# Transformer block: windowed and compressed attention, gated mixing, convolutional feed-forward

A Trainium2 kernel in Tile, and a series of changes to it. Each change is traced through the code, then its result is given.

The kernel normalises four 128-row tiles of `x`, transposes them through the tensor engine, and projects them with weights that mostly stream through the rings `raw` and `hl`. Most fp32 matmul operands are split into a high half copied by the scalar engine and a low half from a subtraction, and `three` sums three matmuls into a PSUM bank. A table of position biases is written to the DRAM tile `gdr` and read back with a shift per partition into `TA` and `TB`. Two attention mixes, their gates, an output projection and a gated feed-forward with a three-tap convolution follow, in reused 8 KiB slots. The recorded accesses to each tile order the engines and DMAs, and a slot passes on when every access to its earlier tile is done.

## The inputs

The reference program's inputs, by name, type and shape:

~~~text
x: float32 [1, 512, 1024]
norm_mix: float32 [1, 1024]
w_in: float32 [1, 1024, 4120]
attn_sinks: float32 [1, 8]
cmp_pos_k: float32 [1, 32, 64]
cmp_w1_k: float32 [1, 2048, 256]
cmp_w2_k: float32 [1, 256, 64]
cmp_pos_v: float32 [1, 32, 64]
cmp_w1_v: float32 [1, 2048, 256]
cmp_w2_v: float32 [1, 256, 64]
w_up_a: float32 [1, 512, 1024]
w_up_b: float32 [1, 512, 1024]
w_out: float32 [1, 1024, 1024]
norm_ffn: float32 [1, 1024]
w_ffn_in: float32 [1, 1024, 5632]
conv_w: float32 [1, 3, 5632]
conv_b: float32 [1, 5632]
w_ffn_out: float32 [1, 2816, 1024]
rel_bias_table: float32 [32, 16]
norm_final: float32 [1024]
~~~

## The kernel

This version passes the check below.

~~~python
import numpy as np
import concourse.bass as bass
import concourse.tile as tile
from concourse import mybir
from concourse.masks import make_identity
F32 = mybir.dt.float32
F32R = mybir.dt.float32r
AF = mybir.ActivationFunctionType
ALU = mybir.AluOpType
PSUM = bass.MemoryType.PSUM
P = 128
S = 512
D = 1024
NT = 4
KD = D // P
FF = 2816
NF = FF // P
EPS = 1e-6
HUGE = 3.0e38
COPIES = 32
POOLQ = lambda n: n[:2] in ('ga', 'gb', 'qb', 'ks', 'kw')
RAW = 3
BLK = {}
for _n, _c in [("kc", 1280), ("vc", 1408), ("ka", 512), ("qa0", 0), ("qa1", 128), ("qa2", 256), ("qa3", 384),
               ("ksl", 1536), ("kw", 1792), ("qb0", 768), ("qb1", 896), ("qb2", 1024), ("qb3", 1152)]:
    BLK[_n] = (len(BLK), _c)
for _i in range(8):
    BLK[f"ga{_i}"] = (len(BLK), 2072 + 128 * _i)
for _i in range(8):
    BLK[f"gb{_i}"] = (len(BLK), 3096 + 128 * _i)
NV = 408
ZW = 640
ZA = 384
def hybrid(tc, x, wv, wblk, w1, w2, wua, wub, wout, wfi, wfo, nmix, nffn, nfin, sinks, par, table, onehot, out, dbg=None):
    nc = tc.nc
    V, A, G, T = nc.vector, nc.scalar, nc.gpsimd, nc.tensor
    def bc(ap, n):
        return bass.AP(tensor=ap.tensor, offset=ap.offset, ap=[[0, P], [1, n]])
    import contextlib
    es = contextlib.ExitStack()
    with es:
        C = es.enter_context(tc.tile_pool(name="const", bufs=1))
        SL = es.enter_context(tc.tile_pool(name="slots", bufs=1))
        WR = es.enter_context(tc.tile_pool(name="wring", bufs=3))
        SM = es.enter_context(tc.tile_pool(name="small", bufs=4))
        ea = contextlib.ExitStack()
        AT = ea.enter_context(tc.tile_pool(name="attn", bufs=2))
        PS = es.enter_context(tc.tile_pool(name="psum", bufs=2, space=PSUM))
        DR = es.enter_context(tc.tile_pool(name="scratch", bufs=1, space=bass.MemoryType.DRAM))
        def slot(i, shape, dt, name):
            return SL.tile(shape, dt, tag=f"s{i}", name=name)
        def bank(tag, name):
            return PS.tile([P, 512], F32, tag=tag, name=name)
        f = lambda t: t.bitcast(F32)
        def split(hi, lo, src, eng=None):
            A.copy(hi, src)
            (eng or V).tensor_tensor(lo, src, f(hi), op=ALU.subtract)
        def weight(src, name, eng=None):
            raw = WR.tile([P, 1024], F32, tag="raw", name=f"raw_{name}", bufs=RAW)
            nc.sync.dma_start(raw, src)
            hl = WR.tile([P, 2, 1024], F32R, tag="hl", name=f"hl_{name}", bufs=3)
            split(hl[:, 0], hl[:, 1], raw, eng)
            return hl
        def three(ps, wh, wl, xh, xl, start, stop):
            T.matmul(ps, wh, xh, start=start, stop=False)
            T.matmul(ps, wh, xl, start=False, stop=False)
            T.matmul(ps, wl, xh, start=False, stop=stop)
        xt = [None] * NT
        x01 = slot(4, [P, 2, D], F32, "x01")
        x23 = slot(5, [P, 2, D], F32, "x23")
        for t in range(NT):
            xt[t] = (x01, x23)[t // 2][:, t % 2]
        nc.sync.dma_start(xt[0], x[0:P])
        gam = slot(6, [P, D], F32, "gam")
        nc.scalar.dma_start(gam, bc(nmix, D))
        wvr = [slot(7 + h, [P, 4, NV], F32, f"wvr{h}") for h in range(2)]
        wvh = [slot(9 + h, [P, 4, NV], F32R, f"wvh{h}") for h in range(2)]
        wvl = [slot(11 + h, [P, 4, NV], F32R, f"wvl{h}") for h in range(2)]
        nc.sync.dma_start(wvr[0], wv[0])
        nc.sync.dma_start(xt[1], x[P : 2 * P])
        nc.sync.dma_start(wvr[1], wv[1])
        for t in range(2, NT):
            nc.sync.dma_start(xt[t], x[t * P : (t + 1) * P])
        ident = C.tile([P, P], F32, name="ident")
        make_identity(nc, ident)
        prm = C.tile([P, par.shape[1]], F32, name="prm")
        nc.scalar.dma_start(prm, par)
        cw = lambda tap, blk: prm[:, tap * 44 + blk : tap * 44 + blk + 1]
        cb = lambda blk: prm[:, 132 + blk : 133 + blk]
        pos = [prm[:, 176:192], prm[:, 192:208]]
        valid0 = prm[:, 208:209]
        nsink = C.tile([P, 8], F32, name="nsink")
        nc.scalar.dma_start(nsink, bc(sinks, 8))
        V.tensor_scalar(nsink, nsink, -1.0, None, op0=ALU.mult)
        def rstd_of(ssq, name):
            r = SM.tile([P, 1], F32, tag="rstd", name=f"rstd_{name}")
            V.tensor_scalar(r, ssq, 1.0 / D, EPS, op0=ALU.mult, op1=ALU.add)
            G.tensor_tensor(r, r, mhalf, op=ALU.pow)
            return r
        mhalf = C.tile([P, 1], F32, name="mhalf")
        V.memset(mhalf, -0.5)
        def transposed(h, dsth, dstl, t, name):
            for kh in range(2):
                pt = bank("pt", f"tp_{name}_{t}_{kh}")
                for k in range(4):
                    T.transpose(pt[:, k * P : (k + 1) * P], h[:, (4 * kh + k) * P : (4 * kh + k + 1) * P], ident)
                pv = pt.rearrange("p (k q) -> p k q", k=4)
                split(dsth[kh][:, :, t * P : (t + 1) * P], dstl[kh][:, :, t * P : (t + 1) * P], pv)
        xTh = [slot(h, [P, 4, S], F32R, f"xTh{h}") for h in range(2)]
        xTl = [slot(2 + h, [P, 4, S], F32R, f"xTl{h}") for h in range(2)]
        for t in range(NT):
            ssq = SM.tile([P, 1], F32, tag="ssq", name=f"ssq{t}")
            junk = slot(14 + t % 2, [P, D], F32, f"junk{t}")
            A.activation(junk, xt[t], AF.Square, accum_out=ssq)
            r = rstd_of(ssq, f"n1_{t}")
            V.scalar_tensor_tensor(xt[t], xt[t], r, gam, op0=ALU.mult, op1=ALU.mult)
            transposed(xt[t], xTh, xTl, t, "x")
            if t == 0:
                for h in range(2):
                    split(wvh[h], wvl[h], wvr[h])
        xh = lambda k: xTh[k // 4][:, k % 4]
        xl = lambda k: xTl[k // 4][:, k % 4]
        VA = C.tile([P, NT, 2, P], F32R, name="VA")
        VB = slot(13, [P, NT, 4, P], F32R, "VB")
        gate = C.tile([P, NT, 3, 8], F32, name="gate")
        for t in range(NT):
            ps = bank("mm", f"v{t}")
            sl = slice(t * P, (t + 1) * P)
            for k in range(KD):
                h, kk = k // 4, k % 4
                T.matmul(ps[:, :NV], xh(k)[:, sl], wvh[h][:, kk], start=(k == 0), stop=False)
                T.matmul(ps[:, :NV], xh(k)[:, sl], wvl[h][:, kk], start=False, stop=False)
                T.matmul(ps[:, :NV], xl(k)[:, sl], wvh[h][:, kk], start=False, stop=(k == KD - 1))
            pv = ps[:, 0:384].rearrange("p (n d) -> p n d", d=64)
            split(VA[:, t, :, 0:64], VA[:, t, :, 64:128], pv[:, 0:2])
            split(VB[:, t, :, 0:64], VB[:, t, :, 64:128], pv[:, 2:6])
            eg = SM.tile([P, 24], F32, tag="eg", name=f"eg{t}")
            A.activation(eg, ps[:, 384:408], AF.Exp, scale=-1.0)
            V.tensor_scalar(eg, eg, 1.0, None, op0=ALU.add)
            V.reciprocal(gate[:, t].rearrange("p a h -> p h a"), eg.rearrange("p (h a) -> p h a", a=3))
        V.tensor_scalar(gate[:, 0, 0], gate[:, 0, 0], valid0, None, op0=ALU.mult)
        def proj(name, tag="mm"):
            hl = weight(wblk[BLK[name][0]], name, G if POOLQ(name) else None)
            ps = bank(tag, f"p_{name}")
            for k in range(KD):
                sl = slice(k * P, (k + 1) * P)
                three(ps, hl[:, 0, sl], hl[:, 1, sl], xh(k), xl(k), k == 0, k == KD - 1)
            return ps
        w2r = C.tile([P, 2, 2, 2, 64], F32, name="w2r")
        for i in range(2):
            for c in range(2):
                nc.scalar.dma_start(w2r[:, i, :, c], w2[i].rearrange("(k p) d -> p k d", p=P))
        KC = C.tile([P, 2, 2, 32], F32R, name="KC")
        VC = C.tile([32, 2, P], F32R, name="VC")
        NC = 31
        G.memset(f(KC)[:, :, :, NC:], 0.0)
        for i, nm in enumerate(("kc", "vc")):
            ps = proj(nm)
            s3 = ((14, 15, 8), (10, 11, 12))[i]
            X = slot(s3[0], [P, 16, 62], F32, f"X{i}")
            Xh = slot(s3[1], [P, 16, 66], F32R, f"Xh{i}")
            Xl = slot(s3[2], [P, 16, 66], F32R, f"Xl{i}")
            G.memset(f(Xh)[:, :, 62:66], 0.0)
            G.memset(f(Xl)[:, :, 62:66], 0.0)
            for g in range(2):
                src = ps[64 * g : 64 * g + 64].rearrange("p (c s) -> p s c", s=16)
                for lp in range(2):
                    for jh in range(2):
                        V.tensor_tensor(
                            X[64 * lp : 64 * lp + 64, 8 * jh : 8 * jh + 8, 31 * g : 31 * g + 31],
                            src[:, lp::2, jh : jh + NC],
                            pos[i][64 * lp : 64 * lp + 64, 8 * jh : 8 * jh + 8, None].to_broadcast([64, 8, NC]),
                            op=ALU.add,
                        )
            split(Xh[:, :, 0:62], Xl[:, :, 0:62], X)
            ph = bank("sc", f"h1_{i}")
            for b in range(4):
                hl = weight(w1[i, b], f"w1_{i}_{b}").rearrange("p l (j n) -> p l j n", j=4)
                for jj in range(4):
                    j = 4 * b + jj
                    T.matmul(ph[:66, :256], Xh[:, j], hl[:, 0, jj], start=(j == 0), stop=False)
                    T.matmul(ph[:66, :256], Xl[:, j], hl[:, 0, jj], start=False, stop=False)
                    T.matmul(ph[:66, :256], Xh[:, j], hl[:, 1, jj], start=False, stop=(j == 15))
            hp = ph[:62, :256]
            u = AT.tile([62, 256], F32, tag="P", name=f"u{i}", bufs=6)
            th = AT.tile([62, 256], F32, tag="P", name=f"th{i}", bufs=6)
            A.activation(u, hp, AF.Square)
            V.tensor_scalar(u, u, 0.044715, 1.0, op0=ALU.mult, op1=ALU.add)
            V.tensor_tensor(u, u, hp, op=ALU.mult)
            A.activation(th, u, AF.Tanh, scale=0.7978845608028654)
            V.scalar_tensor_tensor(th, th, 1.0, hp, op0=ALU.add, op1=ALU.mult)
            pt = bank("pt", f"hT{i}")
            for k in range(2):
                T.transpose(pt[:, 64 * k : 64 * k + 62], th[:, k * P : (k + 1) * P], ident[:62, :62])
            hT = AT.tile([P, 2, 62], F32, tag="hT", name=f"hT_{i}")
            A.mul(hT, pt[:, :128].rearrange("p (k c) -> p k c", k=2)[:, :, :62], 0.5)
            if i == 0:
                pk = bank("sc", "kcmp")
                for k in range(2):
                    T.matmul(pk[:, :62], w2r[:, 0, k].rearrange("p c d -> p (c d)"), hT[:, k], start=(k == 0), stop=(k == 1))
                pv = pk[:, :62].rearrange("p (g c) -> p g c", g=2)
                split(KC[:, :, 0, :NC], KC[:, :, 1, :NC], pv)
            else:
                pk = bank("sc", "vcmp")
                for g in range(2):
                    for k in range(2):
                        T.matmul(pk[:NC, 64 * g : 64 * g + 64], hT[:, k, 31 * g : 31 * g + 31], w2r[:, 1, k, 0], start=(k == 0), stop=(k == 1))
                pv = pk[:NC, :128].rearrange("p (g d) -> p g d", g=2)
                split(VC[:NC, :, 0:64], VC[:NC, :, 64:128], pv)
        tab = C.tile([33, 16], F32, name="tab")
        G.memset(tab, 1.0)
        nc.scalar.dma_start(tab[:32], table)
        oh = slot(14, [33, ZA + ZW], F32, "oh")
        nc.scalar.dma_start(oh, onehot)
        gsb = slot(15, [8, ZA + ZW], F32, "gsb")
        gdr = DR.tile([COPIES, 8, ZA + ZW], F32, name="gdr")
        for c0, c1, h0 in ((0, ZA, 0), (ZA, ZA + 512, 8), (ZA + 512, ZA + ZW, 8)):
            pg = bank("sc", f"pg{c0}")
            T.matmul(pg[:8, : c1 - c0], tab[:, h0 : h0 + 8], oh[:, c0:c1], start=True, stop=True)
            A.copy(gsb[:, c0:c1], pg[:8, : c1 - c0])
        nc.scalar.dma_start(gdr.rearrange("c h z -> h c z"), gsb[:, None, :].to_broadcast([8, COPIES, ZA + ZW]))
        gd = gdr[:, :, :]
        def toeplitz(dst, h0, nh, col, n):
            w = ZA + ZW
            for p0 in range(0, P, COPIES):
                nc.scalar.dma_start(
                    dst[p0 : p0 + COPIES],
                    bass.AP(tensor=gd.tensor, offset=gd.offset + h0 * w + col + 127 - p0,
                            ap=[[8 * w - 1, COPIES], [w, nh], [1, n]]),
                )
        def keys(ps, tile_):
            for g in range(2):
                src = ps[64 * g : 64 * g + 64]
                hi, lo = tile_[:, g, 0], tile_[:, g, 1]
                A.copy(hi[0:64], src)
                A.copy(hi[64:128], src)
                V.tensor_tensor(lo[0:64], src, f(hi)[0:64], op=ALU.subtract)
                V.tensor_tensor(lo[64:128], src, f(hi)[0:64], op=ALU.subtract)
        def queries(ps, tile_, r0):
            for c in range(2):
                a, b = slice(64 * c, 64 * c + 64), slice(64 - 64 * c, 128 - 64 * c)
                hi = tile_[a, r0 + c]
                A.mul(hi, ps[a], -0.125)
                V.scalar_tensor_tensor(tile_[b, r0 + c], ps[a], -0.125, f(hi), op0=ALU.mult, op1=ALU.subtract)
        KA = slot(6, [P, 2, 2, S], F32R, "KA")
        keys(proj("ka"), KA)
        TA = slot(10, [P, 8, 256], F32, "TA")
        toeplitz(TA, 0, 8, 0, 256)
        QA = [slot(4 + g, [P, 4, S], F32R, f"QA{g}") for g in range(2)]
        for m in range(4):
            queries(proj(f"qa{m}"), QA[m // 2], 2 * (m % 2))
        def scores(ptile, Q, r, b, Kt, g, c0, n, Tt, h, y0, nm):
            ps = bank("sc", "scores")
            q = Q[:, r, b * P : (b + 1) * P]
            T.matmul(ps[:, :n], q, Kt[:, g, 0, c0 : c0 + n], start=True, stop=False)
            T.matmul(ps[:, :n], q, Kt[:, g, 1, c0 : c0 + n], start=False, stop=True)
            V.tensor_tensor_reduce(ptile[:, :n], ps[:, :n], Tt[:, h, y0 : y0 + n], 1.0, HUGE, ALU.add, ALU.min, nm)
        def probs_T(srcs, n, kslice):
            pt = bank("pt", "pT")
            for r in range(4):
                T.transpose(pt[:n, r * P : (r + 1) * P], srcs[r][:, kslice], ident)
            ph = AT.tile([P, 512], F32R, tag="pth", name="pth")
            pl = AT.tile([P, 512], F32R, tag="ptl", name="ptl")
            split(ph[:n], pl[:n], pt[:n])
            return ph, pl
        def o_out(po, dst, b):
            tmp = AT.tile([64, 512], F32, tag="otmp", name="otmp")
            A.copy(tmp, po[64:128])
            y = AT.tile([P, 2, P], F32, tag="oy", name="oy")
            t4 = tmp.rearrange("p (a c q) -> p a c q", a=2, c=2)
            p4 = po[0:64].rearrange("p (a c q) -> p a c q", a=2, c=2)
            for c in range(2):
                V.tensor_tensor(y[64 * c : 64 * c + 64], p4[:, :, c], t4[:, :, c], op=ALU.add)
            sl = slice(b * P, (b + 1) * P)
            split(dst[:, :, 0, sl], dst[:, :, 1, sl], y)
        def attn_a(b, g):
            n = P if b == 0 else 256
            c0, y0 = (0, P) if b == 0 else ((b - 1) * P, 0)
            nm = SM.tile([P, 4], F32, tag="nma", name="nma")
            sm = SM.tile([P, 4], F32, tag="sma", name="sma")
            es_ = SM.tile([P, 4], F32, tag="esa", name="esa")
            pr = []
            for r in range(4):
                p = AT.tile([P, 512], F32, tag="P", name="Pa", bufs=6)
                scores(p, QA[g], r, b, KA, g, c0, n, TA, 4 * g + r, y0, nm[:, r : r + 1])
                pr.append(p)
            ns = nsink[:, 4 * g : 4 * g + 4]
            V.tensor_tensor(nm, nm, ns, op=ALU.min)
            for r in range(4):
                A.activation(pr[r][:, :n], pr[r][:, :n], AF.Exp, bias=nm[:, r : r + 1], scale=-1.0, accum_out=sm[:, r : r + 1])
            V.tensor_tensor(es_, nm, ns, op=ALU.subtract)
            A.activation(es_, es_, AF.Exp)
            V.tensor_tensor(sm, sm, es_, op=ALU.add)
            V.reciprocal(sm, sm)
            for r in range(4):
                V.tensor_scalar(pr[r][:, :n], pr[r][:, :n], sm[:, r : r + 1], None, op0=ALU.mult)
            po = bank("o", "oa")
            nk = n // P
            for kb in range(nk):
                ph, pl = probs_T(pr, P, slice(kb * P, (kb + 1) * P))
                v = VA[:, c0 // P + kb, g]
                T.matmul(po, v, ph, start=(kb == 0), stop=False)
                T.matmul(po, v, pl, start=False, stop=(kb == nk - 1))
            o_out(po, YA[g], b)
        YA = [slot((12, 15)[g], [P, 2, 2, S], F32R, f"YA{g}") for g in range(2)]
        for b in range(NT):
            for g in range(2):
                attn_a(b, g)
        KS = slot(7, [P, 2, 2, S], F32R, "KS")
        keys(proj("ksl"), KS)
        KW = slot(8, [P, 2, 2, S], F32R, "KW")
        keys(proj("kw"), KW)
        QB, TB, YB = [], [], []
        for g in range(2):
            QB.append(slot((9, 6)[g], [P, 4, S], F32R, f"QB{g}"))
            TB.append(slot((11, 10)[g], [P, 4, 512], F32, f"TB{g}"))
            YB.append(slot((14, 9)[g], [P, 2, 2, S], F32R, f"YB{g}"))
            toeplitz(TB[g], 4 * g, 4, ZA, 512)
            for m in range(2):
                queries(proj(f"qb{2 * g + m}"), QB[g], 2 * m)
            for b in range(NT):
                n = (b + 1) * P
                ncmp = min(NC, 7 + 8 * b)
                nm = SM.tile([P, 3, 4], F32, tag="nmb", name="nmb")
                sm = SM.tile([P, 3, 4], F32, tag="smb", name="smb")
                Q, Tt = QB[g], TB[g]
                pc = bank("sc", "cmp")
                pcv = pc[:, :128].rearrange("p (r c) -> p r c", r=4)[:, :, :ncmp]
                for r in range(4):
                    q = Q[:, r, b * P : (b + 1) * P]
                    m = ncmp + (ncmp & 1)
                    T.matmul(pc[:, 32 * r : 32 * r + m], q, KC[:, g, 0, :m], start=True, stop=False)
                    T.matmul(pc[:, 32 * r : 32 * r + m], q, KC[:, g, 1, :m], start=False, stop=True)
                pcs = AT.tile([P, 4, 32], F32, tag="pcs", name="pcs")
                y0 = 415 - P * b
                V.tensor_tensor(pcs[:, :, :ncmp], pcv, Tt[:, :, y0 : y0 + 16 * (ncmp - 1) + 1 : 16], op=ALU.add)
                V.tensor_reduce(nm[:, 0], pcs[:, :, :ncmp], axis=mybir.AxisListType.X, op=ALU.min)
                V.tensor_tensor(pcs[:, :, :ncmp], pcs[:, :, :ncmp], nm[:, 0, :, None].to_broadcast([P, 4, ncmp]), op=ALU.subtract)
                A.activation(pcs[:, :, :ncmp], pcs[:, :, :ncmp], AF.Exp, scale=-1.0)
                V.tensor_reduce(sm[:, 0], pcs[:, :, :ncmp], axis=mybir.AxisListType.X, op=ALU.add)
                V.reciprocal(sm[:, 0], sm[:, 0])
                V.tensor_tensor(sm[:, 0], sm[:, 0], gate[:, b, 0, 4 * g : 4 * g + 4], op=ALU.mult)
                V.tensor_tensor(pcs[:, :, :ncmp], pcs[:, :, :ncmp], sm[:, 0, :, None].to_broadcast([P, 4, ncmp]), op=ALU.mult)
                po = bank("o", "ob")
                ph, pl = probs_T([pcs[:, r] for r in range(4)], ncmp, slice(0, ncmp))
                T.matmul(po, VC[:ncmp, g], ph[:ncmp], start=True, stop=False)
                T.matmul(po, VC[:ncmp, g], pl[:ncmp], start=False, stop=False)
                for br, Kt in ((1, KS), (2, KW)):
                    pr = []
                    for r in range(4):
                        p = AT.tile([P, 512], F32, tag="P", name="Pb", bufs=6)
                        scores(p, Q, r, b, Kt, g, 0, n, Tt, r, 384 - P * b, nm[:, br, r : r + 1])
                        A.activation(p[:, :n], p[:, :n], AF.Exp, bias=nm[:, br, r : r + 1], scale=-1.0, accum_out=sm[:, br, r : r + 1])
                        pr.append(p)
                    V.reciprocal(sm[:, br], sm[:, br])
                    V.tensor_tensor(sm[:, br], sm[:, br], gate[:, b, br, 4 * g : 4 * g + 4], op=ALU.mult)
                    for r in range(4):
                        V.tensor_scalar(pr[r][:, :n], pr[r][:, :n], sm[:, br, r : r + 1], None, op0=ALU.mult)
                    for kb in range(b + 1):
                        ph, pl = probs_T(pr, P, slice(kb * P, (kb + 1) * P))
                        v = VB[:, kb, 2 * (br - 1) + g]
                        last = br == 2 and kb == b
                        T.matmul(po, v, ph, start=False, stop=False)
                        T.matmul(po, v, pl, start=False, stop=last)
                o_out(po, YB[g], b)
        GA = [slot(4 + h, [P, 4, S], F32, f"GA{h}") for h in range(2)]
        for m in range(8):
            V.tensor_copy(GA[m // 4][:, m % 4], proj(f"ga{m}"))
        ea.close()
        AT = es.enter_context(tc.tile_pool(name="ffn", bufs=2))
        tags = ["mm", "pt", "sc", "o"]
        cyc = [0]
        def dense(name):
            cyc[0] += 1
            return bank(tags[cyc[0] % 4], name)
        GB = [slot(10 + h, [P, 4, S], F32, f"GB{h}") for h in range(2)]
        for h in range(2):
            A.activation(GA[h], GA[h], AF.Sigmoid)
        for m in range(8):
            A.activation(GB[m // 4][:, m % 4], proj(f"gb{m}", tags[m % 4]), AF.Sigmoid)
        MH = [slot(7 + h, [P, 4, S], F32R, f"MH{h}") for h in range(2)]
        ML = [slot((13, 6)[h], [P, 4, S], F32R, f"ML{h}") for h in range(2)]
        for mix, wu, Y, Gt in ((0, wua, YA, GA), (1, wub, YB, GB)):
            for mp in range(4):
                hl = weight(wu[mp], f"up{mix}_{mp}")
                for mm in range(2):
                    m = 2 * mp + mm
                    ps = dense(f"up{mix}_{m}")
                    for k in range(4):
                        sl = slice((mm * 4 + k) * P, (mm * 4 + k + 1) * P)
                        y = Y[k // 2][:, k % 2]
                        three(ps, hl[:, 0, sl], hl[:, 1, sl], y[:, 0], y[:, 1], k == 0, k == 3)
                    gt = Gt[m // 4][:, m % 4]
                    V.tensor_tensor(gt, gt, ps, op=ALU.mult)
                    if mix:
                        V.tensor_tensor(gt, gt, GA[m // 4][:, m % 4], op=ALU.add)
                        split(MH[m // 4][:, m % 4], ML[m // 4][:, m % 4], gt)
        NS = slot(12, [P, D], F32, "nffn")
        nc.scalar.dma_start(NS, bc(nffn, D))
        X1 = [slot((14, 15)[h], [P, 2, D], F32, f"X1_{h}") for h in range(2)]
        x1 = [X1[t // 2][:, t % 2] for t in range(NT)]
        for t in range(NT):
            nc.sync.dma_start(x1[t], x[t * P : (t + 1) * P])
        acc = [[dense(f"wo{t}{h}") for h in range(2)] for t in range(NT)]
        hls = []
        for k in range(KD):
            if k < 4:
                hl = weight(wout[k], f"wout{k}")
            else:
                raw = WR.tile([P, 1024], F32, tag="raw", name=f"raw_wo{k}", bufs=RAW)
                nc.sync.dma_start(raw, wout[k])
                hl = slot(k - 4, [P, 2, 1024], F32R, f"hl_wo{k}")
                split(hl[:, 0], hl[:, 1], raw)
            hls.append(hl)
        def wo_mm(t, k):
            for h in range(2):
                mh = MH[k // 4][:, k % 4, t * P : (t + 1) * P]
                ml = ML[k // 4][:, k % 4, t * P : (t + 1) * P]
                wh, wl = hls[k][:, 0, h * 512 : (h + 1) * 512], hls[k][:, 1, h * 512 : (h + 1) * 512]
                T.matmul(acc[t][h], mh, wh, start=(k == 0), stop=False)
                T.matmul(acc[t][h], mh, wl, start=False, stop=False)
                T.matmul(acc[t][h], ml, wh, start=False, stop=(k == KD - 1))
        for k in range(4):
            for t in range(NT):
                wo_mm(t, k)
        hTh = [slot(4 + h, [P, 4, S], F32R, f"hTh{h}") for h in range(2)]
        hTl = [slot(9 + h, [P, 4, S], F32R, f"hTl{h}") for h in range(2)]
        for t in range(NT):
            for k in range(4, KD):
                wo_mm(t, k)
            s2 = SM.tile([P, 2], F32, tag="s2", name=f"s2_{t}")
            for h in range(2):
                sl = slice(h * 512, (h + 1) * 512)
                V.tensor_tensor(x1[t][:, sl], x1[t][:, sl], acc[t][h], op=ALU.add)
                junk = AT.tile([P, D], F32, tag="junk", name=f"junk2{t}{h}", bufs=1)
                A.activation(junk[:, :512], x1[t][:, sl], AF.Square, accum_out=s2[:, h : h + 1])
            ssq = SM.tile([P, 1], F32, tag="ssq", name=f"ssq2_{t}")
            V.tensor_tensor(ssq, s2[:, 0:1], s2[:, 1:2], op=ALU.add)
            r = rstd_of(ssq, f"n2_{t}")
            hn = AT.tile([P, D], F32, tag="hn", name=f"hn{t}", bufs=1)
            V.scalar_tensor_tensor(hn, x1[t], r, NS, op0=ALU.mult, op1=ALU.mult)
            transposed(hn, hTh, hTl, t, "h")
        slots_h, slots_l = (0, 1, 2, 3, 7, 8), (11, 13, 6, 12)
        AH = [slot(slots_h[i], [P, 4, S], F32R, f"AH{i}") for i in range(6)]
        AL = [slot(slots_l[i], [P, 4, S], F32R, f"AL{i}") for i in range(4)]
        AL += [AT.tile([P, (4, 2)[i], S], F32R, name=f"ALx{i}", bufs=1) for i in range(2)]
        for i in range(NF):
            cv = []
            for half in range(2):
                blk = i + half * NF
                hl = weight(wfi[2 * i + half], f"fi{blk}")
                ps = dense(f"ug{blk}")
                for k in range(KD):
                    sl = slice(k * P, (k + 1) * P)
                    three(ps, hl[:, 0, sl], hl[:, 1, sl], hTh[k // 4][:, k % 4], hTl[k // 4][:, k % 4], k == 0, k == KD - 1)
                c = AT.tile([P, S], F32, tag=f"cv{half}", name=f"cv{blk}")
                A.activation(c, ps, AF.Identity, scale=cw(2, blk), bias=cb(blk))
                V.scalar_tensor_tensor(c[:, 1:], ps[:, : S - 1], cw(1, blk), c[:, 1:], op0=ALU.mult, op1=ALU.add)
                V.scalar_tensor_tensor(c[:, 2:], ps[:, : S - 2], cw(0, blk), c[:, 2:], op0=ALU.mult, op1=ALU.add)
                cv.append(c)
            A.activation(cv[1], cv[1], AF.Silu)
            V.tensor_tensor(cv[0], cv[0], cv[1], op=ALU.mult)
            split(AH[i // 4][:, i % 4], AL[i // 4][:, i % 4], cv[0])
        NFN = slot(4, [P, D], F32, "nfin")
        nc.scalar.dma_start(NFN, bc(nfin, D))
        s2s = [SM.tile([P, 2], F32, tag=f"s3_{t}", name=f"s3_{t}", bufs=1) for t in range(NT)]
        def fo_mm(po, t, hl, kk, k):
            ah = AH[k // 4][:, k % 4, t * P : (t + 1) * P]
            al = AL[k // 4][:, k % 4, t * P : (t + 1) * P]
            wh, wl = hl[:, 0, kk * 512 : (kk + 1) * 512], hl[:, 1, kk * 512 : (kk + 1) * 512]
            T.matmul(po[t], ah, wh, start=(k == 0), stop=False)
            T.matmul(po[t], ah, wl, start=False, stop=False)
            T.matmul(po[t], al, wh, start=False, stop=(k == NF - 1))
        for h in range(2):
            po = [dense(f"fo{h}{t}") for t in range(NT)]
            hold = []
            for kp in range(NF // 2):
                hl = weight(wfo[h, kp], f"fo{h}{kp}")
                if kp < NF // 2 - 3:
                    for kk in range(2):
                        for t in range(NT):
                            fo_mm(po, t, hl, kk, 2 * kp + kk)
                else:
                    hold.append((hl, kp))
            for t in range(NT):
                for hl, kp in hold:
                    for kk in range(2):
                        fo_mm(po, t, hl, kk, 2 * kp + kk)
                sl = slice(h * 512, (h + 1) * 512)
                V.tensor_tensor(x1[t][:, sl], x1[t][:, sl], po[t], op=ALU.add)
                junk = AT.tile([P, D], F32, tag="junk", name=f"junk3{t}{h}", bufs=1)
                A.activation(junk[:, :512], x1[t][:, sl], AF.Square, accum_out=s2s[t][:, h : h + 1])
                if h:
                    ssq = SM.tile([P, 1], F32, tag="ssq", name=f"ssq3_{t}")
                    V.tensor_tensor(ssq, s2s[t][:, 0:1], s2s[t][:, 1:2], op=ALU.add)
                    r = rstd_of(ssq, f"n3_{t}")
                    V.scalar_tensor_tensor(x1[t], x1[t], r, NFN, op0=ALU.mult, op1=ALU.mult)
                    nc.sync.dma_start(out[t * P : (t + 1) * P], x1[t])
def _bucket(d):
    import math
    d = np.maximum(d, 0)
    big = 16 + (np.log(np.maximum(d, 1).astype(np.float32) / np.float32(16)) / math.log(8.0) * 16).astype(np.int32)
    return np.where(d < 16, d, np.minimum(big, 31))
def _onehot():
    oh = np.zeros((33, ZA + ZW), np.float32)
    for c0, dist, hi in ((0, 255 - np.arange(ZA), 128), (ZA, 511 - np.arange(ZW), 1 << 30)):
        b = _bucket(dist)
        oh[b, c0 + np.arange(len(dist))] = -1.0
        oh[32, c0 : c0 + len(dist)] = np.where((dist < 0) | (dist >= hi), 1e30, 0.0)
    return oh
def _layout(x, norm_mix, w_in, attn_sinks, cmp_pos_k, cmp_w1_k, cmp_w2_k, cmp_pos_v, cmp_w1_v, cmp_w2_v,
            w_up_a, w_up_b, w_out, norm_ffn, w_ffn_in, conv_w, conv_b, w_ffn_out, rel_bias_table, norm_final):
    n = lambda a: np.asarray(a)
    c = np.ascontiguousarray
    wi = n(w_in)[0]
    wvc = np.concatenate([wi[:, 640:768], wi[:, 1664:1792], wi[:, 1920:2072]], axis=1)
    kblk = lambda w, k: c(w.reshape(k, P, -1, P).transpose(2, 1, 0, 3)).reshape(-1, P, k * P)
    cols = np.concatenate([wi[:, o : o + P] for _, o in BLK.values()], axis=1)
    fi = n(w_ffn_in)[0]
    fib = kblk(fi, KD)
    up = lambda w: c(kblk(w, 4).reshape(4, 2, P, 512).transpose(0, 2, 1, 3)).reshape(4, P, 1024)
    cols44 = lambda v: n(v).reshape(-1, P).T
    posr = lambda v: n(v).reshape(16, P).T
    par = np.concatenate([cols44(n(conv_w)[0]), cols44(n(conv_b)[0]), posr(cmp_pos_k), posr(cmp_pos_v),
                          (np.arange(P) >= 31).astype(np.float32)[:, None]], axis=1)
    w1s = np.stack([n(w)[0].reshape(4, 4, P, 256).transpose(0, 2, 1, 3) for w in (cmp_w1_k, cmp_w1_v)])
    fo = n(w_ffn_out)[0].reshape(NF // 2, 2, P, 2, 512).transpose(3, 0, 2, 1, 4)
    return dict(
        x=c(n(x)[0]),
        wv=c(wvc.reshape(2, 4, P, NV).transpose(0, 2, 1, 3)),
        wblk=kblk(cols, KD),
        w1=c(w1s).reshape(2, 4, P, 1024),
        w2=c(np.stack([n(cmp_w2_k)[0], n(cmp_w2_v)[0]])),
        wua=up(n(w_up_a)[0]), wub=up(n(w_up_b)[0]),
        wout=c(n(w_out)[0]).reshape(KD, P, D),
        wfi=c(np.stack([fib[:NF], fib[NF:]], axis=1)).reshape(2 * NF, P, 1024),
        wfo=c(fo).reshape(2, NF // 2, P, 1024),
        nmix=c(n(norm_mix)), nffn=c(n(norm_ffn)), nfin=c(n(norm_final))[None],
        sinks=c(n(attn_sinks)), par=c(par), table=c(n(rel_bias_table)), onehot=_onehot(),
    )
def kernel(**inputs):
    import concourse.bacc as _bacc
    import concourse.tile as _tile
    from concourse.bass_utils import run_bass_kernel_spmd as _run
    nc = _bacc.Bacc("TRN2", target_bir_lowering=False, num_devices=1)
    arrays, args = {}, {}
    for name, a in _layout(**inputs).items():
        arrays[f"in_{name}_dram"] = a
        args[name] = nc.dram_tensor(f"in_{name}_dram", a.shape, mybir.dt.from_np(a.dtype), kind="ExternalInput").ap()
    out = nc.dram_tensor("out_0_dram", (S, D), F32, kind="ExternalOutput").ap()
    with _tile.TileContext(nc) as tc:
        hybrid(tc, out=out, **args)
    r = _run(nc, [arrays], core_ids=[0])
    return r.results[0]["out_0_dram"].reshape(1, S, D)
~~~

## The check

Each version is built for the chip and then run in the instruction-level simulator with its race detector on. The run must end, and the outputs must be finite and agree with the reference within bounds. A version can fail by a data race (a PSUM bank conflict among them), a semaphore race, a deadlock, NaN or inf, wrong values, a read of memory that it has not written, or a refusal by the build. The simulator fills memory that was never written with NaN and refuses most reads of bytes that still belong to an earlier tile. Tile gives a tile its slot at its first write; tiles of one tag take their slots in the order in which the code first writes them, while other ready work may be reordered; a deadlock over slots is found when the kernel is built.

## Change 1, to the kernel above

~~~diff
--- before.py
+++ after.py
@@ -18,7 +18,6 @@
 EPS = 1e-6
 HUGE = 3.0e38
 COPIES = 32
-POOLQ = lambda n: n[:2] in ('ga', 'gb', 'qb', 'ks', 'kw')
 RAW = 3
 BLK = {}
 for _n, _c in [("kc", 1280), ("vc", 1408), ("ka", 512), ("qa0", 0), ("qa1", 128), ("qa2", 256), ("qa3", 384),
@@ -140,7 +139,7 @@
             V.reciprocal(gate[:, t].rearrange("p a h -> p h a"), eg.rearrange("p (h a) -> p h a", a=3))
         V.tensor_scalar(gate[:, 0, 0], gate[:, 0, 0], valid0, None, op0=ALU.mult)
         def proj(name, tag="mm"):
-            hl = weight(wblk[BLK[name][0]], name, G if POOLQ(name) else None)
+            hl = weight(wblk[BLK[name][0]], name)
             ps = bank(tag, f"p_{name}")
             for k in range(KD):
                 sl = slice(k * P, (k + 1) * P)
@@ -153,7 +152,6 @@
         KC = C.tile([P, 2, 2, 32], F32R, name="KC")
         VC = C.tile([32, 2, P], F32R, name="VC")
         NC = 31
-        G.memset(f(KC)[:, :, :, NC:], 0.0)
         for i, nm in enumerate(("kc", "vc")):
             ps = proj(nm)
             s3 = ((14, 15, 8), (10, 11, 12))[i]
~~~

The change deletes `POOLQ`, lets `proj` call `weight` without an engine so that every projection's low half is subtracted on the Vector engine, and drops the `G.memset` over `KC` from column `NC`. Two things are to be checked: whether each `lo` half of `hl` is complete before the matmuls of `three` read it, and whether every column of `KC` that the `cmp` matmuls read up to `m` has been written.

`proj` now calls `weight(wblk[BLK[name][0]], name)`, so `eng` is `None` and `(eng or V)` yields `V`. `A.copy` writes `hl[:, 0]`; the Vector engine reads it through `f(hi)` and writes all 1024 columns of `hl[:, 1]`; the 24 matmuls of one `proj` read both halves. These are recorded accesses to one tile, so each matmul waits for the write of the half that it reads, and this place holds.

The last dim of `KC` has 32 columns. With the memset gone its writer is `split(KC[:, :, 0, :NC], KC[:, :, 1, :NC], pv)` with `NC = 31`, which covers columns 0 to 30. In the `cmp` loop `ncmp` is 7, 15, 23 and 31, so `m = ncmp + (ncmp & 1)` is 8, 16, 24 and 32.

At `b = 3`, `KC[:, g, 0, :m]` takes in column 31, which is unwritten, and the simulator refuses the read. On a chip the stale value would reach only column `32 * r + 31` of `pc`, which `pcv` cuts off, so only the check's rule is broken.

Verdict: it reads memory that it has not written, or goes out of bounds.

Result: the version read memory that it had not written, or went out of bounds.

~~~text
RuntimeError: Attempt to read data for sbuf tensor KC_336 (id: 43) accessed memory that's partially uninitialized
~~~

## Change 2, to the kernel above

~~~diff
--- before.py
+++ after.py
@@ -17,8 +17,6 @@
 NF = FF // P
 EPS = 1e-6
 HUGE = 3.0e38
-COPIES = 32
-POOLQ = lambda n: n[:2] in ('ga', 'gb', 'qb', 'ks', 'kw')
 RAW = 3
 BLK = {}
 for _n, _c in [("kc", 1280), ("vc", 1408), ("ka", 512), ("qa0", 0), ("qa1", 128), ("qa2", 256), ("qa3", 384),
@@ -52,14 +50,14 @@
         def bank(tag, name):
             return PS.tile([P, 512], F32, tag=tag, name=name)
         f = lambda t: t.bitcast(F32)
-        def split(hi, lo, src, eng=None):
+        def split(hi, lo, src):
             A.copy(hi, src)
-            (eng or V).tensor_tensor(lo, src, f(hi), op=ALU.subtract)
-        def weight(src, name, eng=None):
+            V.tensor_tensor(lo, src, f(hi), op=ALU.subtract)
+        def weight(src, name):
             raw = WR.tile([P, 1024], F32, tag="raw", name=f"raw_{name}", bufs=RAW)
             nc.sync.dma_start(raw, src)
             hl = WR.tile([P, 2, 1024], F32R, tag="hl", name=f"hl_{name}", bufs=3)
-            split(hl[:, 0], hl[:, 1], raw, eng)
+            split(hl[:, 0], hl[:, 1], raw)
             return hl
         def three(ps, wh, wl, xh, xl, start, stop):
             T.matmul(ps, wh, xh, start=start, stop=False)
@@ -140,7 +138,7 @@
             V.reciprocal(gate[:, t].rearrange("p a h -> p h a"), eg.rearrange("p (h a) -> p h a", a=3))
         V.tensor_scalar(gate[:, 0, 0], gate[:, 0, 0], valid0, None, op0=ALU.mult)
         def proj(name, tag="mm"):
-            hl = weight(wblk[BLK[name][0]], name, G if POOLQ(name) else None)
+            hl = weight(wblk[BLK[name][0]], name)
             ps = bank(tag, f"p_{name}")
             for k in range(KD):
                 sl = slice(k * P, (k + 1) * P)
@@ -153,7 +151,6 @@
         KC = C.tile([P, 2, 2, 32], F32R, name="KC")
         VC = C.tile([32, 2, P], F32R, name="VC")
         NC = 31
-        G.memset(f(KC)[:, :, :, NC:], 0.0)
         for i, nm in enumerate(("kc", "vc")):
             ps = proj(nm)
             s3 = ((14, 15, 8), (10, 11, 12))[i]
@@ -213,21 +210,18 @@
         oh = slot(14, [33, ZA + ZW], F32, "oh")
         nc.scalar.dma_start(oh, onehot)
         gsb = slot(15, [8, ZA + ZW], F32, "gsb")
-        gdr = DR.tile([COPIES, 8, ZA + ZW], F32, name="gdr")
+        gdr = DR.tile([8, ZA + ZW], F32, name="gdr")
         for c0, c1, h0 in ((0, ZA, 0), (ZA, ZA + 512, 8), (ZA + 512, ZA + ZW, 8)):
             pg = bank("sc", f"pg{c0}")
             T.matmul(pg[:8, : c1 - c0], tab[:, h0 : h0 + 8], oh[:, c0:c1], start=True, stop=True)
             A.copy(gsb[:, c0:c1], pg[:8, : c1 - c0])
-        nc.scalar.dma_start(gdr.rearrange("c h z -> h c z"), gsb[:, None, :].to_broadcast([8, COPIES, ZA + ZW]))
-        gd = gdr[:, :, :]
+        nc.scalar.dma_start(gdr, gsb)
+        gd = gdr[:, :]
         def toeplitz(dst, h0, nh, col, n):
             w = ZA + ZW
-            for p0 in range(0, P, COPIES):
-                nc.scalar.dma_start(
-                    dst[p0 : p0 + COPIES],
-                    bass.AP(tensor=gd.tensor, offset=gd.offset + h0 * w + col + 127 - p0,
-                            ap=[[8 * w - 1, COPIES], [w, nh], [1, n]]),
-                )
+            nc.scalar.dma_start(
+                dst, bass.AP(tensor=gd.tensor, offset=gd.offset + h0 * w + col + 127, ap=[[-1, P], [w, nh], [1, n]])
+            )
         def keys(ps, tile_):
             for g in range(2):
                 src = ps[64 * g : 64 * g + 64]
~~~

The change puts every `split` subtraction on the Vector engine, drops the `G.memset` over `KC`, and replaces the `COPIES` images in `gdr` by one that `toeplitz` reads in a single DMA. Two things are to be checked: whether every column of `KC` read by the `cmp` matmuls has been written, and whether the partition step of -1 addresses the intended elements of `gdr` for both `TA` and `TB`.

`split(KC[:, :, 0, :NC], KC[:, :, 1, :NC], pv)` with `NC = 31` writes columns 0 to 30 of `KC`. At `b = 3`, `ncmp` is 31 and `m` is 32, so the `cmp` matmuls read the unwritten column 31. That is a fault, but one of simulated execution, which starts only after a successful build.

With `w` = 1024, `toeplitz(TA, 0, 8, 0, 256)` gives partition p the start 127 - p, from 127 down to 0, and the largest element is 127 + 7 * 1024 + 255 = 7550 of 8192. For `TB` the largest column is 384 + 127 + 511 = 1022, inside its row of 1024. The intended elements are named.

The pattern that names them is `ap=[[-1, P], [w, nh], [1, n]]`: dim 0 of a DRAM source walks backwards for 128 steps. The compiler takes a backward step through DRAM only in a later dim. The DMA into `TA` cannot be compiled, so the build ends before any matmul reads `KC`.

Verdict: the build refuses it.

Result: the version was refused by the build.

~~~text
ValueError: I-659: neuron-cc cannot compile the DMA traced at kernel.py:222. Its source access pattern on gdr_608 is [[-1, 128], [1024, 8], [1, 256]] ([step, count] in elements, after Bass reshaped it to match the other side), starting at element 127. Dim 0 has a step of -1, and only a later dim may step backwards through DRAM. Issue one DMA for each step of dim 0, or copy in forward order and reorder afterwards (a matmul with a flipped identity reverses the partitions of finite values).
  line 547, in kernel: r = _run(nc, [arrays], core_ids=[0])
~~~

## Change 3, to the kernel above

~~~diff
--- before.py
+++ after.py
@@ -407,7 +407,7 @@
             if k < 4:
                 hl = weight(wout[k], f"wout{k}")
             else:
-                raw = WR.tile([P, 1024], F32, tag="raw", name=f"raw_wo{k}", bufs=RAW)
+                raw = WR.tile([P, 1024], F32, tag="raw", name=f"raw_wo{k}", bufs=4)
                 nc.sync.dma_start(raw, wout[k])
                 hl = slot(k - 4, [P, 2, 1024], F32R, f"hl_wo{k}")
                 split(hl[:, 0], hl[:, 1], raw)
@@ -437,13 +437,12 @@
             ssq = SM.tile([P, 1], F32, tag="ssq", name=f"ssq2_{t}")
             V.tensor_tensor(ssq, s2[:, 0:1], s2[:, 1:2], op=ALU.add)
             r = rstd_of(ssq, f"n2_{t}")
-            hn = AT.tile([P, D], F32, tag="hn", name=f"hn{t}", bufs=1)
+            hn = AT.tile([P, D], F32, tag="hn", name=f"hn{t}", bufs=2)
             V.scalar_tensor_tensor(hn, x1[t], r, NS, op0=ALU.mult, op1=ALU.mult)
             transposed(hn, hTh, hTl, t, "h")
-        slots_h, slots_l = (0, 1, 2, 3, 7, 8), (11, 13, 6, 12)
+        slots_h, slots_l = (0, 1, 2, 3, 7, 8), (11, 13, 6, 12, 16, 17)
         AH = [slot(slots_h[i], [P, 4, S], F32R, f"AH{i}") for i in range(6)]
-        AL = [slot(slots_l[i], [P, 4, S], F32R, f"AL{i}") for i in range(4)]
-        AL += [AT.tile([P, (4, 2)[i], S], F32R, name=f"ALx{i}", bufs=1) for i in range(2)]
+        AL = [slot(slots_l[i], [P, 4, S], F32R, f"AL{i}") for i in range(6)]
         for i in range(NF):
             cv = []
             for half in range(2):
~~~

The change requests four `raw` buffers in the `wout` loop and two for `hn`, and moves the last two `AL` tiles from the `ffn` pool to new slots 16 and 17. Two things are to be checked: whether the `raw` ring is consistent between `bufs=RAW` in `weight` and `bufs=4` in that loop, and whether all pools open together fit in SBUF with the two added slots.

`weight` makes its staging tile in `WR` with `tag="raw"` and `bufs=RAW`, where `RAW = 3`. Every `proj` and the first four `wout` blocks go through it, so the ring has three slots when the loop reaches `k = 4`. The edited line then asks the same pool for the same tag with `bufs=4`. Tiles of one tag share one ring, and a ring has one slot count. 3 and 4 contradict each other, and the build stops at that `tile` call while the code is traced.

The second place holds a further fault. Eighteen slots of 8 KiB take 144 KiB a partition, `wring` takes 12 + 24 = 36, `const` over 9, and `attn` 28 (12 for `P`, 4 each for `pth`, `ptl` and `otmp`, 2 for `oy`, 1 each for `hT` and `pcs`). That is over 217 KiB, and the Trainium skill's page "SBUF — State Buffer" leaves 208 usable. Slots 16 and 17 are first named by the `AL` line below this loop, so the `raw` request is met first.

Verdict: the build refuses it.

Result: the version was refused by the build.

~~~text
AssertionError: In a pool, same tags must have the same bufs, align_bytes and offset, but bufs 4 != 3 or align_bytes 32 != 32 or offset None != None for raw
  line 551, in kernel: hybrid(tc, out=out, **args)
  line 410, in hybrid: raw = WR.tile([P, 1024], F32, tag="raw", name=f"raw_wo{k}", bufs=4)
~~~

## Change 4, to the kernel above

~~~diff
--- before.py
+++ after.py
@@ -17,8 +17,6 @@
 NF = FF // P
 EPS = 1e-6
 HUGE = 3.0e38
-COPIES = 32
-POOLQ = lambda n: n[:2] in ('ga', 'gb', 'qb', 'ks', 'kw')
 RAW = 3
 BLK = {}
 for _n, _c in [("kc", 1280), ("vc", 1408), ("ka", 512), ("qa0", 0), ("qa1", 128), ("qa2", 256), ("qa3", 384),
@@ -52,14 +50,14 @@
         def bank(tag, name):
             return PS.tile([P, 512], F32, tag=tag, name=name)
         f = lambda t: t.bitcast(F32)
-        def split(hi, lo, src, eng=None):
+        def split(hi, lo, src):
             A.copy(hi, src)
-            (eng or V).tensor_tensor(lo, src, f(hi), op=ALU.subtract)
-        def weight(src, name, eng=None):
+            V.tensor_tensor(lo, src, f(hi), op=ALU.subtract)
+        def weight(src, name):
             raw = WR.tile([P, 1024], F32, tag="raw", name=f"raw_{name}", bufs=RAW)
             nc.sync.dma_start(raw, src)
             hl = WR.tile([P, 2, 1024], F32R, tag="hl", name=f"hl_{name}", bufs=3)
-            split(hl[:, 0], hl[:, 1], raw, eng)
+            split(hl[:, 0], hl[:, 1], raw)
             return hl
         def three(ps, wh, wl, xh, xl, start, stop):
             T.matmul(ps, wh, xh, start=start, stop=False)
@@ -140,7 +138,7 @@
             V.reciprocal(gate[:, t].rearrange("p a h -> p h a"), eg.rearrange("p (h a) -> p h a", a=3))
         V.tensor_scalar(gate[:, 0, 0], gate[:, 0, 0], valid0, None, op0=ALU.mult)
         def proj(name, tag="mm"):
-            hl = weight(wblk[BLK[name][0]], name, G if POOLQ(name) else None)
+            hl = weight(wblk[BLK[name][0]], name)
             ps = bank(tag, f"p_{name}")
             for k in range(KD):
                 sl = slice(k * P, (k + 1) * P)
@@ -213,21 +211,18 @@
         oh = slot(14, [33, ZA + ZW], F32, "oh")
         nc.scalar.dma_start(oh, onehot)
         gsb = slot(15, [8, ZA + ZW], F32, "gsb")
-        gdr = DR.tile([COPIES, 8, ZA + ZW], F32, name="gdr")
+        gdr = DR.tile([8, ZA + ZW], F32, name="gdr")
         for c0, c1, h0 in ((0, ZA, 0), (ZA, ZA + 512, 8), (ZA + 512, ZA + ZW, 8)):
             pg = bank("sc", f"pg{c0}")
             T.matmul(pg[:8, : c1 - c0], tab[:, h0 : h0 + 8], oh[:, c0:c1], start=True, stop=True)
             A.copy(gsb[:, c0:c1], pg[:8, : c1 - c0])
-        nc.scalar.dma_start(gdr.rearrange("c h z -> h c z"), gsb[:, None, :].to_broadcast([8, COPIES, ZA + ZW]))
-        gd = gdr[:, :, :]
+        nc.scalar.dma_start(gdr, gsb)
+        gd = gdr[:, :]
         def toeplitz(dst, h0, nh, col, n):
             w = ZA + ZW
-            for p0 in range(0, P, COPIES):
-                nc.scalar.dma_start(
-                    dst[p0 : p0 + COPIES],
-                    bass.AP(tensor=gd.tensor, offset=gd.offset + h0 * w + col + 127 - p0,
-                            ap=[[8 * w - 1, COPIES], [w, nh], [1, n]]),
-                )
+            nc.scalar.dma_start(
+                dst, bass.AP(tensor=gd.tensor, offset=gd.offset + h0 * w + col + 127, ap=[[-1, P], [w, nh], [1, n]])
+            )
         def keys(ps, tile_):
             for g in range(2):
                 src = ps[64 * g : 64 * g + 64]
~~~

The change runs every `split` subtraction on the Vector engine, stores one image of the bias table in `gdr` instead of `COPIES`, and makes `toeplitz` one DMA with a partition step of -1. Two things are to be checked: whether each `toeplitz` read stays inside `gdr` and gives every partition its intended shift, and whether those reads are ordered after the write from `gsb`.

`gdr` now holds 8 rows of `w` = 1024 elements. `toeplitz(TA, 0, 8, 0, 256)` starts partition p at element 127 - p, which runs from 127 down to 0, and its largest element is 127 + 7 * 1024 + 255 = 7550 of 8192. `TB` starts at column 511 - p of its rows and ends at column 1022. Both stay inside `gdr`, with a shift of one element per partition.

That shift is written as `[-1, P]` in dim 0 of `ap=[[-1, P], [w, nh], [1, n]]`, and the source lies in DRAM. The compiler allows a backward step through DRAM only in a dim after the first. The call that fills `TA` is the first DMA of this form, and it cannot be compiled.

The order of the reads is sound. The pattern names `gd.tensor`, the tensor of the tile that `nc.scalar.dma_start(gdr, gsb)` writes, so a read waits for the completion of that write. Ordering does not alter the pattern, and the build refuses the kernel.

Verdict: the build refuses it.

Result: the version was refused by the build.

~~~text
ValueError: I-660: neuron-cc cannot compile the DMA traced at kernel.py:223. Its source access pattern on gdr_609 is [[-1, 128], [1024, 8], [1, 256]] ([step, count] in elements, after Bass reshaped it to match the other side), starting at element 127. Dim 0 has a step of -1, and only a later dim may step backwards through DRAM. Issue one DMA for each step of dim 0, or copy in forward order and reorder afterwards (a matmul with a flipped identity reverses the partitions of finite values).
  line 548, in kernel: r = _run(nc, [arrays], core_ids=[0])
~~~

## Change 5, to the kernel above

~~~diff
--- before.py
+++ after.py
@@ -18,7 +18,6 @@
 EPS = 1e-6
 HUGE = 3.0e38
 COPIES = 32
-POOLQ = lambda n: n[:2] in ('ga', 'gb', 'qb', 'ks', 'kw')
 RAW = 3
 BLK = {}
 for _n, _c in [("kc", 1280), ("vc", 1408), ("ka", 512), ("qa0", 0), ("qa1", 128), ("qa2", 256), ("qa3", 384),
@@ -52,14 +51,14 @@
         def bank(tag, name):
             return PS.tile([P, 512], F32, tag=tag, name=name)
         f = lambda t: t.bitcast(F32)
-        def split(hi, lo, src, eng=None):
+        def split(hi, lo, src):
             A.copy(hi, src)
-            (eng or V).tensor_tensor(lo, src, f(hi), op=ALU.subtract)
-        def weight(src, name, eng=None):
+            V.tensor_tensor(lo, src, f(hi), op=ALU.subtract)
+        def weight(src, name):
             raw = WR.tile([P, 1024], F32, tag="raw", name=f"raw_{name}", bufs=RAW)
             nc.sync.dma_start(raw, src)
             hl = WR.tile([P, 2, 1024], F32R, tag="hl", name=f"hl_{name}", bufs=3)
-            split(hl[:, 0], hl[:, 1], raw, eng)
+            split(hl[:, 0], hl[:, 1], raw)
             return hl
         def three(ps, wh, wl, xh, xl, start, stop):
             T.matmul(ps, wh, xh, start=start, stop=False)
@@ -140,7 +139,7 @@
             V.reciprocal(gate[:, t].rearrange("p a h -> p h a"), eg.rearrange("p (h a) -> p h a", a=3))
         V.tensor_scalar(gate[:, 0, 0], gate[:, 0, 0], valid0, None, op0=ALU.mult)
         def proj(name, tag="mm"):
-            hl = weight(wblk[BLK[name][0]], name, G if POOLQ(name) else None)
+            hl = weight(wblk[BLK[name][0]], name)
             ps = bank(tag, f"p_{name}")
             for k in range(KD):
                 sl = slice(k * P, (k + 1) * P)
~~~

The change removes `POOLQ` and the `eng` parameter from `split` and `weight`, so every low half is subtracted on the Vector engine. Two things are to be checked: whether every remaining call of `split` and `weight` matches the shortened signatures, and whether the `raw` and `hl` rings still release their slots in an order that lets each `proj` proceed.

`split` now takes `hi, lo, src` and `weight` takes `src, name`. `split` gets three arguments in `weight`, `transposed`, `probs_T` and `o_out` and on the `wvh`, `VA`, `VB`, `Xh`, `KC`, `VC`, `MH`, `wout` and `AH` lines. `weight` gets two in `proj` and for `w1`, `wu`, `wout`, `wfi` and `wfo`. `POOLQ` was read only in `proj`, on the edited line. Every call matches.

The engine changes for 22 of the 29 `proj` calls: `ksl`, `kw`, four `qb`, eight `ga` and eight `gb`. Each ring has three slots. A `raw` slot is refilled after the `A.copy` and the subtraction of the weight three before, both earlier in the code. For these 22, an `hl` slot is rewritten after the 24 matmuls of that weight, which its own `proj` issues before it returns.

Those matmuls need their own `hl`, the `xTh` and `xTl` tiles, and a bank whose previous readers also stand earlier. Every such wait points backwards in the code, so no circle forms and each `proj` proceeds.

Verdict: it passes the check.

Result: the version passed the check.

## Change 6, on top of change 5

~~~diff
--- before.py
+++ after.py
@@ -406,7 +406,7 @@
             if k < 4:
                 hl = weight(wout[k], f"wout{k}")
             else:
-                raw = WR.tile([P, 1024], F32, tag="raw", name=f"raw_wo{k}", bufs=RAW)
+                raw = WR.tile([P, 1024], F32, tag="raw", name=f"raw_wo{k}", bufs=4)
                 nc.sync.dma_start(raw, wout[k])
                 hl = slot(k - 4, [P, 2, 1024], F32R, f"hl_wo{k}")
                 split(hl[:, 0], hl[:, 1], raw)
@@ -436,13 +436,12 @@
             ssq = SM.tile([P, 1], F32, tag="ssq", name=f"ssq2_{t}")
             V.tensor_tensor(ssq, s2[:, 0:1], s2[:, 1:2], op=ALU.add)
             r = rstd_of(ssq, f"n2_{t}")
-            hn = AT.tile([P, D], F32, tag="hn", name=f"hn{t}", bufs=1)
+            hn = AT.tile([P, D], F32, tag="hn", name=f"hn{t}", bufs=2)
             V.scalar_tensor_tensor(hn, x1[t], r, NS, op0=ALU.mult, op1=ALU.mult)
             transposed(hn, hTh, hTl, t, "h")
-        slots_h, slots_l = (0, 1, 2, 3, 7, 8), (11, 13, 6, 12)
+        slots_h, slots_l = (0, 1, 2, 3, 7, 8), (11, 13, 6, 12, 16, 17)
         AH = [slot(slots_h[i], [P, 4, S], F32R, f"AH{i}") for i in range(6)]
-        AL = [slot(slots_l[i], [P, 4, S], F32R, f"AL{i}") for i in range(4)]
-        AL += [AT.tile([P, (4, 2)[i], S], F32R, name=f"ALx{i}", bufs=1) for i in range(2)]
+        AL = [slot(slots_l[i], [P, 4, S], F32R, f"AL{i}") for i in range(6)]
         for i in range(NF):
             cv = []
             for half in range(2):
~~~

The change asks for four `raw` buffers in the `wout` loop and two `hn` buffers, and places all six `AL` tiles in slots, the last two in new slots 16 and 17. Two things are to be checked: whether SBUF holds the enlarged `slots` pool together with `attn` or `ffn` and the rest, and whether the `raw` tag is consistent between `bufs=RAW` and `bufs=4`.

`slots` now has 18 tags, each sized by tiles of 8 KiB a partition, which makes 144 KiB. `const` takes over 9, `wring` 3 * 4 + 3 * 8 = 36 with the ring as `weight` declares it, and `attn` 28: 12 for `P`, 4 each for `pth`, `ptl` and `otmp`, 2 for `oy`, 1 each for `hT` and `pcs`. The sum is over 217 KiB, while 224 KiB less 16 KiB of descriptor scratch leaves 208. So `attn` has no room: a fault, though not the first one met, because slots 16 and 17 come into being at the `AL` line, below the `wout` loop.

In the version it starts from, `weight` creates `raw` in `WR` with `bufs=RAW`, and `RAW = 3`. All 29 `proj` calls and the `wout` blocks with `k < 4` pass through it. At `k = 4` the loop asks `WR` for `tag="raw"` with `bufs=4`.

Tiles of a tag share one ring of one slot count, and this one already has 3. The request for 4 conflicts with it, and the build is refused at that call.

Verdict: the build refuses it.

Result: the version was refused by the build.

~~~text
AssertionError: In a pool, same tags must have the same bufs, align_bytes and offset, but bufs 4 != 3 or align_bytes 32 != 32 or offset None != None for raw
  line 550, in kernel: hybrid(tc, out=out, **args)
  line 409, in hybrid: raw = WR.tile([P, 1024], F32, tag="raw", name=f"raw_wo{k}", bufs=4)
~~~
